# Regrouping the attention tail by step: the order of `attended` and `inverse` on the vector engine, the `out_done` wait in `weigh`, and the placement of the filler projections

A Trainium2 kernel in raw Bass, reviewed for correctness before it was run.

## The reference

~~~python
import math
import jax, jax.numpy as jnp
from jax import lax
import numpy as np
D_MODEL = 1024
BATCH = 1
SEQ = 1024
DEPTH = 2
A_HEADS = 8
A_HEAD_DIM = 64
A_WIDTH = A_HEADS * A_HEAD_DIM
IDX_HEADS = 8
IDX_DIM = 64
TOPK_MAX = 256
Q_BLOCK = 128
REL_BUCKETS = 32
REL_MAX_DIST = 128
B_HEADS = 4
B_KEY_DIM = 64
B_VAL_DIM = 128
B_KEY_WIDTH = B_HEADS * B_KEY_DIM
B_VAL_WIDTH = B_HEADS * B_VAL_DIM
GATE_RANK = 16
GATE_NORMALIZER = 16.0
GLA_CHUNK = 64
LRU_WIDTH = D_MODEL
LRU_BLOCKS = 4
LRU_BLOCK_DIM = LRU_WIDTH // LRU_BLOCKS
CONV_WIDTH = 4
LRU_C = 8.0
EPS = 1e-6
N_EVEN = (DEPTH + 1) // 2
N_ODD = DEPTH // 2
EVEN_SPLIT_SIZES = (
    A_WIDTH, A_WIDTH, A_WIDTH, A_WIDTH,
    IDX_HEADS * IDX_DIM, IDX_DIM, IDX_HEADS,
    B_KEY_WIDTH, B_KEY_WIDTH, B_VAL_WIDTH,
    B_VAL_WIDTH, GATE_RANK,
)
EVEN_IN = sum(EVEN_SPLIT_SIZES)
MIX_WIDTH_EVEN = A_WIDTH + B_VAL_WIDTH
kernel_name = "hybrid_dsa_gla_rglru_sandwich"
def split_points(sizes):
    pts, acc = [], 0
    for sz in sizes[:-1]:
        acc += sz
        pts.append(acc)
    return pts
def rmsnorm(x, w):
    xf = x.astype(jnp.float32)
    y = xf * lax.rsqrt(jnp.mean(xf * xf, axis=-1, keepdims=True) + EPS)
    return (y * w.astype(jnp.float32)).astype(x.dtype)
def t5_bucket(rel):
    n = jnp.maximum(rel, 0)
    max_exact = REL_BUCKETS // 2
    nf = jnp.maximum(n, 1).astype(jnp.float32)
    large = max_exact + (jnp.log(nf / max_exact) / math.log(REL_MAX_DIST / max_exact)
                         * (REL_BUCKETS - max_exact)).astype(jnp.int32)
    large = jnp.minimum(large, REL_BUCKETS - 1)
    return jnp.where(n < max_exact, n, large)
def dsa_attention(q, k, v, q_idx, k_idx, w_idx, rel_table):
    b, s, h, dh = q.shape
    topk = min(TOPK_MAX, s // 4)
    nblk = s // Q_BLOCK
    key_pos = jnp.arange(s)
    def to_blocks(t):
        return jnp.moveaxis(t.reshape(b, nblk, Q_BLOCK, *t.shape[2:]), 1, 0)
    def block_fn(args):
        qb, qib, wb, blk = args
        q_pos = blk * Q_BLOCK + jnp.arange(Q_BLOCK)
        causal = key_pos[None, :] <= q_pos[:, None]
        il = jnp.einsum('bthd,bsd->bths', qib, k_idx).astype(jnp.float32) * IDX_DIM ** -0.5
        score = jnp.einsum('bth,bths->bts', wb.astype(jnp.float32), jax.nn.relu(il))
        score = jnp.where(causal[None], score, -jnp.inf)
        _, idx = lax.top_k(score, topk)
        valid = idx <= q_pos[None, :, None]
        k_sel = jax.vmap(lambda kk, ii: kk[ii])(k, idx)
        v_sel = jax.vmap(lambda vv, ii: vv[ii])(v, idx)
        bias = rel_table[t5_bucket(q_pos[None, :, None] - idx)].astype(jnp.float32)
        logits = jnp.einsum('bthd,btkhd->bthk', qb, k_sel).astype(jnp.float32) * dh ** -0.5
        logits = logits + jnp.moveaxis(bias, -1, -2)
        logits = jnp.where(valid[:, :, None, :], logits, -jnp.inf)
        p = jax.nn.softmax(logits, axis=-1).astype(v.dtype)
        return jnp.einsum('bthk,btkhd->bthd', p, v_sel)
    outs = lax.map(block_fn, (to_blocks(q), to_blocks(q_idx), to_blocks(w_idx),
                              jnp.arange(nblk)))
    return jnp.moveaxis(outs, 0, 1).reshape(b, s, h, dh)
def gla_chunked(q, k, v, log_a):
    b, s, h, dk = q.shape
    dv = v.shape[-1]
    c = GLA_CHUNK
    n = s // c
    f32 = jnp.float32
    def chunk(t):
        return t.astype(f32).reshape(b, n, c, h, t.shape[-1])
    qc = chunk(q) * dk ** -0.5
    kc, vc, gc = chunk(k), chunk(v), chunk(log_a)
    G = jnp.cumsum(gc, axis=2)
    G_last = G[:, :, -1:]
    q_dec = qc * jnp.exp(G)
    k_dec = kc * jnp.exp(-G)
    k_tail = kc * jnp.exp(G_last - G)
    A = jnp.einsum('bnihd,bnjhd->bnhij', q_dec, k_dec)
    mask = jnp.tril(jnp.ones((c, c), dtype=bool))
    A = jnp.where(mask, A, 0.0)
    o_intra = jnp.einsum('bnhij,bnjhv->bnihv', A, vc)
    chunk_state = jnp.einsum('bnjhd,bnjhv->bnhdv', k_tail, vc)
    decay = jnp.exp(G_last[:, :, 0])
    def step(S, inp):
        d, u = inp
        return d[..., None] * S + u, S
    S0 = jnp.zeros((b, h, dk, dv), f32)
    _, S_prev = lax.scan(step, S0, (jnp.moveaxis(decay, 1, 0), jnp.moveaxis(chunk_state, 1, 0)))
    S_prev = jnp.moveaxis(S_prev, 0, 1)
    o_inter = jnp.einsum('bnihd,bnhdv->bnihv', q_dec, S_prev)
    return (o_intra + o_inter).reshape(b, s, h, dv)
def head_rmsnorm(o):
    of = o.astype(jnp.float32)
    return of * lax.rsqrt(jnp.mean(of * of, axis=-1, keepdims=True) + EPS)
def causal_dwconv(x, w, bias):
    s = x.shape[1]
    xp = jnp.pad(x, ((0, 0), (CONV_WIDTH - 1, 0), (0, 0)))
    y = xp[:, 0:s] * w[0]
    for j in range(1, CONV_WIDTH):
        y = y + xp[:, j:j + s] * w[j]
    return y + bias
def rglru(x, w_a, b_a, w_x, b_x, lam):
    b, s, w = x.shape
    xb = x.reshape(b, s, LRU_BLOCKS, LRU_BLOCK_DIM)
    r = jax.nn.sigmoid((jnp.einsum('bsnd,nde->bsne', xb, w_a).reshape(b, s, w) + b_a).astype(jnp.float32))
    i = jax.nn.sigmoid((jnp.einsum('bsnd,nde->bsne', xb, w_x).reshape(b, s, w) + b_x).astype(jnp.float32))
    log_a = -LRU_C * r * jax.nn.softplus(-lam.astype(jnp.float32))
    a = jnp.exp(log_a)
    mult = jnp.sqrt(-jnp.expm1(2.0 * log_a))
    u = mult * (i * x.astype(jnp.float32))
    def combine(e1, e2):
        a1, b1 = e1
        a2, b2 = e2
        return a1 * a2, a2 * b1 + b2
    _, hs = lax.associative_scan(combine, (a, u), axis=1)
    return hs.astype(x.dtype)
def setup_inputs(seed: int = 0) -> dict:
    key = jax.random.key(seed)
    ks = jax.random.split(key, 20)
    f32 = jnp.float32
    def nrm(k, shape, scale):
        return jax.random.normal(k, shape, f32) * scale
    u = jax.random.uniform(ks[16], (N_ODD, LRU_WIDTH), f32, 0.9, 0.999)
    a0 = u ** (1.0 / LRU_C)
    return {
        'x': nrm(ks[0], (BATCH, SEQ, D_MODEL), 1.0),
        'rel_bias': nrm(ks[1], (REL_BUCKETS, A_HEADS), 0.2),
        'pre_norm': 1.0 + nrm(ks[2], (DEPTH, D_MODEL), 0.05),
        'post_norm': 1.0 + nrm(ks[3], (DEPTH, D_MODEL), 0.05),
        'even_w_in': nrm(ks[4], (N_EVEN, D_MODEL, EVEN_IN), D_MODEL ** -0.5),
        'even_gate_w2': nrm(ks[5], (N_EVEN, GATE_RANK, B_KEY_WIDTH), GATE_RANK ** -0.5),
        'even_gate_b2': nrm(ks[6], (N_EVEN, B_KEY_WIDTH), 0.1),
        'even_w_out': nrm(ks[7], (N_EVEN, MIX_WIDTH_EVEN, D_MODEL), MIX_WIDTH_EVEN ** -0.5),
        'odd_w_in': nrm(ks[8], (N_ODD, D_MODEL, 2 * LRU_WIDTH), D_MODEL ** -0.5),
        'odd_conv_w': nrm(ks[9], (N_ODD, CONV_WIDTH, LRU_WIDTH), CONV_WIDTH ** -0.5),
        'odd_conv_b': nrm(ks[10], (N_ODD, LRU_WIDTH), 0.02),
        'odd_w_a': nrm(ks[11], (N_ODD, LRU_BLOCKS, LRU_BLOCK_DIM, LRU_BLOCK_DIM), LRU_BLOCK_DIM ** -0.5),
        'odd_b_a': nrm(ks[12], (N_ODD, LRU_WIDTH), 0.02),
        'odd_w_x': nrm(ks[13], (N_ODD, LRU_BLOCKS, LRU_BLOCK_DIM, LRU_BLOCK_DIM), LRU_BLOCK_DIM ** -0.5),
        'odd_b_x': nrm(ks[14], (N_ODD, LRU_WIDTH), 0.02),
        'odd_lambda': jnp.log(a0) - jnp.log1p(-a0),
        'odd_w_out': nrm(ks[15], (N_ODD, LRU_WIDTH, D_MODEL), LRU_WIDTH ** -0.5),
    }
def reference(x, rel_bias, pre_norm, post_norm, even_w_in, even_gate_w2, even_gate_b2,
              even_w_out, odd_w_in, odd_conv_w, odd_conv_b, odd_w_a, odd_b_a, odd_w_x,
              odd_b_x, odd_lambda, odd_w_out):
    b, s, _ = x.shape
    even_pts = split_points(EVEN_SPLIT_SIZES)
    for layer in range(DEPTH):
        h = rmsnorm(x, pre_norm[layer])
        if layer % 2 == 0:
            e = layer // 2
            proj = h @ even_w_in[e]
            (aq, ak, av, ag, iq, ik, iw, bq, bk, bv, bg, blr) = jnp.split(proj, even_pts, axis=-1)
            a_out = dsa_attention(
                aq.reshape(b, s, A_HEADS, A_HEAD_DIM),
                ak.reshape(b, s, A_HEADS, A_HEAD_DIM),
                av.reshape(b, s, A_HEADS, A_HEAD_DIM),
                iq.reshape(b, s, IDX_HEADS, IDX_DIM), ik,
                iw * IDX_HEADS ** -0.5, rel_bias)
            a_out = a_out.reshape(b, s, A_WIDTH) * jax.nn.silu(ag)
            gate_logit = (blr @ even_gate_w2[e] + even_gate_b2[e]).astype(jnp.float32)
            log_a = jax.nn.log_sigmoid(gate_logit) / GATE_NORMALIZER
            g_out = gla_chunked(
                bq.reshape(b, s, B_HEADS, B_KEY_DIM),
                bk.reshape(b, s, B_HEADS, B_KEY_DIM),
                bv.reshape(b, s, B_HEADS, B_VAL_DIM),
                log_a.reshape(b, s, B_HEADS, B_KEY_DIM))
            g_out = head_rmsnorm(g_out).reshape(b, s, B_VAL_WIDTH).astype(x.dtype) * jax.nn.silu(bg)
            mix = jnp.concatenate([a_out, g_out], axis=-1) @ even_w_out[e]
        else:
            o = layer // 2
            proj = h @ odd_w_in[o]
            xr, g = jnp.split(proj, [LRU_WIDTH], axis=-1)
            xr = causal_dwconv(xr, odd_conv_w[o], odd_conv_b[o])
            hr = rglru(xr, odd_w_a[o], odd_b_a[o], odd_w_x[o], odd_b_x[o], odd_lambda[o])
            mix = (hr * jax.nn.silu(g)) @ odd_w_out[o]
        x = x + rmsnorm(mix, post_norm[layer])
    return x
_drawn_inputs = setup_inputs
def setup_inputs(seed=0):
    import zlib
    import numpy as np
    out = dict(_drawn_inputs(seed))
    spreads = {}
    factors = {'rel_bias': 3.087, 'odd_b_a': 22.387, 'odd_b_x': 8.0}
    for name, (base, spread) in spreads.items():
        noise = np.random.default_rng([zlib.crc32(name.encode()), seed]).standard_normal(out[name].shape)
        drawn = base * np.exp(spread * noise) if base else spread * noise
        out[name] = __import__('jax').numpy.asarray(drawn.astype(out[name].dtype))
    for name, factor in factors.items():
        out[name] = (out[name] * factor).astype(out[name].dtype)
    return out
~~~

## The kernel before

This version passed the check below.

Parts that the change does not touch are left out, as marked.

~~~python
from contextlib import ExitStack, contextmanager
from itertools import zip_longest
import numpy as np
import concourse.bass as bass
from concourse import mybir
F32 = mybir.dt.float32
F32R = mybir.dt.float32r
BF16 = mybir.dt.bfloat16
I32 = mybir.dt.int32
ALU = mybir.AluOpType
ACT = mybir.ActivationFunctionType
P = 128
T = 1024
D = 1024
NT = T // P
KD = D // P
HALF = 512
A_HEADS, A_DIM = 8, 64
PAIRS = A_HEADS // 2
TOPK = 256
B_HEADS, B_KEY, B_VAL = 4, 64, 128
CHUNK = 64
NCH = T // CHUNK
RANK = 16
BUCKETS, MAX_DIST = 32, 128
NEAR = 2 * P
LRU_BLOCKS = 4
EPS = 1e-6
LRU_C = 8.0
NEG = -3.0e38
AQ, AK, AV, AG = 0, 512, 1024, 1536
IQ, IK, BQ, BV, BG, BLR = 2048, 2560, 2632, 3144, 3656, 4168
IW_BLR_AT = 96
QBS = list(range(TOPK // P, NT))
GROUPS = ([2, 5, 7], [3, 4, 6])
COL = {qb: n for n, qb in enumerate(GROUPS[0] + GROUPS[1])}
BITS = 31
LOGIT_SCALE = (A_DIM ** -0.5, 1.0)
# ... lines 39 to 56 left out
def build(nc, x, rel_bias, pre_norm, post_norm, even_w_in, even_gate_w2, gate_b2, even_w_out,
          odd_w_in, odd_channels, odd_w_a, odd_w_x, odd_w_out, near_buckets, out):
    ctx = ExitStack()
    KB = 1024
    BASE = 16512
# ... lines 62 to 65 left out
    def dram(name, shape):
        return nc.dram_tensor(name, shape, F32).ap()
    def sem(name):
        return ctx.enter_context(nc.semaphore(name))
# ... lines 70 to 115 left out
    SM = R1 + 40 * KB + 256
# ... lines 117 to 189 left out
    ps = ctx.enter_context(nc.psum_tensor("ps", [P, 8, HALF], F32))
# ... lines 191 to 198 left out
    C_BQK, C_BV, C_AG, C_BG, C_AV, C_PAIR, C_WOE, C_ODD, C_WOO = 4, 8, 12, 16, 20, 24, 32, 40, 56
    def dst_slot(c):
        return c % 2 if C_AV <= c < C_WOE else c % 4
    Q_IQ, Q_MIX, Q_IW, Q_BQK, Q_BV, Q_AG, Q_BG, Q_GATE, Q_AV, Q_PAIR = 0, 8, 10, 11, 19, 35, 43, 51, 55, 71
# ... lines 203 to 210 left out
            return Q_AG + 2 * (c - C_AG) + 2
        return Q_AV + NT * ((c - C_AV) // 2 + 1)
    small_in = sem("small_in")
    x_in = [sem("x_in0"), sem("x_in1")]
    raw_in = [sem("raw_in0"), sem("raw_in1")]
    mixed_in, mixed_pad, mixed_hi, mixed_lo = sem("mixed_in"), sem("mixed_pad"), sem("mixed_hi"), sem("mixed_lo")
    w_hi, w_lo = sem("w_hi"), sem("w_lo")
    const_done = sem("const_done")
    rms_ready, h_ready, h_turned, hh_done, hl_done = (sem(n) for n in ("rms_ready", "h_ready", "h_turned", "hh_done", "hl_done"))
    proj_full, proj_high, proj_free = sem("proj_full"), sem("proj_high"), sem("proj_free")
    bias_sum, bias_row, bias_out = sem("bias_sum"), sem("bias_row"), sem("bias_out")
    ik_twice = sem("ik_twice")
    sc_full, relu_done, acc_done, diag_done, upper_done = (sem(n) for n in ("sc_full", "relu_done", "acc_done", "diag_done", "upper_done"))
    mask_ready, mask_low, near_base = sem("mask_ready"), sem("mask_low"), sem("near_base")
    gate_out = [sem("gate_out0"), sem("gate_out1")]
    w2_in = sem("w2_in")
    gla_const, ln_ready, cum_ready, exp_ready, decs_ready = (sem(n) for n in ("gla_const", "ln_ready", "cum_ready", "exp_ready", "decs_ready"))
    kn_full, kn_ready, att_full, att_ready, u_full, st_ready, o_full, o_out, gla_norm, gla_scaled = (
        sem(n) for n in ("kn_full", "kn_ready", "att_full", "att_ready", "u_full", "st_ready", "o_full", "o_out", "gla_norm", "gla_scaled"))
    gla_root, upper_used = sem("gla_root"), sem("upper_used")
    gla_out = [sem("gla_out0"), sem("gla_out1")]
    near_in = [sem(f"near_in{i}") for i in range(4)]
    near_ready = sem("near_ready")
    s_full, s_masked, max_ready, exp_done = ([sem(f"{n}{e}") for e in range(2)] for n in ("s_full", "s_masked", "max_ready", "exp_done"))
    turn_full, turn_out, pv_done, out_done = sem("turn_full"), sem("turn_out"), sem("pv_done"), sem("out_done")
    gt_in = [sem("gt_in0"), sem("gt_in1")]
    g_back_in, sig_done, silu_done, mixT_full, mix_done = (sem(n) for n in ("g_back_in", "sig_done", "silu_done", "mixT_full", "mix_done"))
    row_in, units_begun = sem("row_in"), sem("units_begun")
    ms_hi, ms_lo, mix_full, post_rms, post_done, x1_ready = (sem(n) for n in ("ms_hi", "ms_lo", "mix_full", "post_rms", "post_done", "x1_ready"))
    x1_in, x1_out = [sem("x1_in0"), sem("x1_in1")], [sem("x1_out0"), sem("x1_out1")]
    rms1_ready, h1_ready, h1_turned, h1h_done, h1l_done = (sem(n) for n in ("rms1_ready", "h1_ready", "h1_turned", "h1h_done", "h1l_done"))
    par_in, lam_1, lam_3 = sem("par_in"), sem("lam_1"), sem("lam_3")
    gw_in, gw_hi, gw_lo, gw_used = sem("gw_in"), sem("gw_hi"), sem("gw_lo"), sem("gw_used")
    xr_ready, conv_done, xch_done, xcl_done = sem("xr_ready"), sem("conv_done"), sem("xch_done"), sem("xcl_done")
    odd_full, xr_pad, sgg_done, silu_g_done = sem("odd_full"), sem("xr_pad"), sem("sgg_done"), sem("silu_g_done")
    gate_full, gate_sig, decay_done, tanh_done, ratio_done, mult_done, y_done = (
        sem(n) for n in ("gate_full", "gate_sig", "decay_done", "tanh_done", "ratio_done", "mult_done", "y_done"))
    x2_in, o2_out = [sem("x2_in0"), sem("x2_in1")], [sem("o2_out0"), sem("o2_out1")]
    ys_hi, ys_lo, mix2_full, post2_rms, post2_done, x2_ready = (sem(n) for n in ("ys_hi", "ys_lo", "mix2_full", "post2_rms", "post2_done", "x2_ready"))
    dve_step, act_step, pool_step, pe_step = sem("dve_step"), sem("act_step"), sem("pool_step"), sem("pe_step")
    S_BANK = [2, 4]
    IX_BANK = [2, 4, 6]
    TURN_BANK = [1, 6]
    def PAIR_BANK(p, f):
        return (0, 7)[f % 2] if p == 0 else 0
    def keys(qb):
        return max(NEAR, (qb + 1) * P)
    NW = PAIRS * NT
    STEPS = NW + 1
    UNITS, TURNS, units_at, turns_of = [], [], [], []
    for a in range(STEPS):
        units_at.append([])
        for e in range(2):
            if 0 <= a - e < NW:
                p, qb = divmod(a - e, NT)
                units_at[-1].append(len(UNITS))
                turns_of.append([])
                for first in range(0, qb + 1, 4):
                    turns_of[-1].append(len(TURNS))
                    TURNS.append((len(UNITS), first, min(4, qb + 1 - first)))
                UNITS.append((p, e, qb))
    NU, NG = len(UNITS), len(TURNS)
    def nth(u):
        p, e, qb = UNITS[u]
        return p * NT + qb
    def turns_at(a):
        return [g for u in units_at[a] for g in turns_of[u]] if 0 <= a < STEPS else []
    def unit_of(n, e):
        return UNITS.index((n // NT, e, n % NT))
    def buffer_of(u):
        p, e, qb = UNITS[u]
        return (nth(u) + e) % 2 * 2 + e
    def filler(a):
        p, i = divmod(a, NT)
        return [(p + 1, (2 * i + n) // 4, (2 * i + n) % 4) for n in range(2)] if p + 1 < PAIRS else []
    block = ctx.enter_context(nc.Block())
    @block.sync
    def _(sp):
        def load_raw(c):
            if c >= 2:
                sp.wait_ge(w_lo, c - 1)
            starts = {0: IQ, C_BQK: BQ, C_BV: BV, C_AG: AG, C_BG: BG, C_AV: AV}
            if c < C_PAIR:
                at_col = starts[c // 4 * 4] + c % 4 * P
                src = w_even[:, :, at_col:at_col + P]
            elif c < C_WOE:
                at_col = (AQ, AK)[c % 2] + (c - C_PAIR) // 2 * P
                src = w_even[:, :, at_col:at_col + P]
            elif c < C_ODD or c >= C_WOO:
                k = c - (C_WOE if c < C_ODD else C_WOO)
                w = even_w_out if c < C_ODD else odd_w_out
                sp.dma_start(raw_row[:, c % 2, :], w[0, k * P:(k + 1) * P, :]).then_inc(raw_in[c % 2], 16)
                return
            else:
                n, j = divmod(c - C_ODD, 4)
                at_col = j // 2 * D + (2 * n + j % 2) * P
                src = w_odd[:, :, at_col:at_col + P]
            sp.dma_start(raw[:, c % 2, :, :], src).then_inc(raw_in[c % 2], 16)
        def load_x(t):
            if t >= 2:
                sp.wait_ge(h_ready, t - 1)
            sp.dma_start(xt0[:, t % 2, :], x[0, t * P:(t + 1) * P, :]).then_inc(x_in[t % 2], 16)
        sp.dma_start(wpre0[:, :], row(pre_norm[0])).then_inc(small_in, 16)
        load_x(0)
        load_x(1)
        load_raw(0)
        load_raw(1)
        for t in range(2, NT):
            load_x(t)
        sp.dma_start(rawm[:, :, 0:BQ - IK], w_even[:, :, IK:BQ]).then_inc(mixed_in, 16)
        sp.dma_start(rawm[:, :, IW_BLR_AT:IW_BLR_AT + RANK], w_even[:, :, BLR:BLR + RANK]).then_inc(mixed_in, 16)
        sp.wait_ge(bias_row, 1)
        sp.dma_start(bias_d, brow[:, :].unsqueeze(1).to_broadcast([A_HEADS, P, 3 * P])).then_inc(bias_out, 16)
        for c in range(4):
            load_raw(c + 2)
        sp.wait_ge(proj_free, Q_IW)
        sp.dma_start(ikH[64:P, :].bitcast(F32), ikH[0:64, :].bitcast(F32)).then_inc(ik_twice, 16)
        sp.dma_start(ikL[64:P, :].bitcast(F32), ikL[0:64, :].bitcast(F32)).then_inc(ik_twice, 16)
        sp.wait_ge(mixed_lo, 1)
        sp.dma_start(w2[IW_BLR_AT:IW_BLR_AT + RANK, :, :], even_gate_w2[0].rearrange("r (a c) -> r a c", a=2)).then_inc(w2_in, 16)
        for c in range(6, C_AG + 3):
            load_raw(c)
        for c in range(C_AG, C_AV):
            for hf in range(2):
                sp.wait_ge(proj_free, Q_AG + 2 * (c - C_AG) + hf + 1)
                sp.dma_start(gate_d[c - C_AG, :, hf * HALF:(hf + 1) * HALF], gst[:, hf, :]).then_inc(gate_out[hf], 16)
            if c + 3 < C_AV + 2:
                load_raw(c + 3)
        load_raw(C_AV + 2)
        load_raw(C_AV + 3)
        load_raw(C_PAIR)
        load_raw(C_PAIR + 1)
        for t in range(NT):
            sp.wait_ge(gla_scaled, t + 1)
            sp.dma_start(gla_d[t * P:(t + 1) * P, :], g_st[:, t % 2, :]).then_inc(gla_out[t % 2], 16)
        sp.dma_start(odd_par, odd_channels).then_inc(par_in, 16)
        def load_near(p):
            for e in range(2):
                if p >= 2:
                    sp.wait_ge(near_ready, UNITS.index((p - 2, e, NT - 1)) + 1)
                sp.dma_start(near[:, p % 2 * 2 + e, :], bass.AP(tensor=bias_d.tensor, offset=(2 * p + e) * P * 3 * P + P - 1,
                                                                ap=[[3 * P - 1, P], [1, NEAR]])).then_inc(near_in[p % 2 * 2 + e], 16)
# ... lines 353 to 366 left out
        load_raw(C_ODD + 1)
        sp.wait_ge(out_done, NU)
        sp.dma_start(g_back[:, :, :], gla_d.rearrange("(t p) n -> p t n", p=P)).then_inc(g_back_in, 16)
        sp.dma_start(wpost[:, :], row(post_norm[0])).then_inc(row_in, 16)
# ... lines 371 to 376 left out
        for t in range(NT + 2):
            if t < NT:
# ... lines 379 to 381 left out
                sp.dma_start(xt1[:, t % 2, :], x[0, t * P:(t + 1) * P, :]).then_inc(x1_in[t % 2], 16)
            if t >= 1 and t - 1 < NT:
                u = t - 1
                sp.wait_ge(x1_ready, u + 1)
# ... lines 386 to 389 left out
        def load_gates(n):
            for g, w in enumerate((odd_w_a, odd_w_x)):
                sp.dma_start(gw_raw[:, g, :, :], w[0, n].rearrange("(k p) e -> p k e", p=P)).then_inc(gw_in, 16)
        load_gates(0)
# ... lines 394 to 414 left out
    def _(pool):
# ... lines 416 to 437 left out
        low(5)
        for n, qb in enumerate(QBS):
            pool.wait_ge(acc_done, A_HEADS * (n + 1))
            diag = score_of(qb)[:, qb * P:(qb + 1) * P]
# ... lines 442 to 489 left out
        def near_bias(u):
            p, e, qb = UNITS[u]
            w = min(NEAR, (qb + 1) * P)
            pool.wait_ge(near_in[p % 2 * 2 + e], 16 * (p // 2 + 1))
            if e:
                pool.wait_ge(s_masked[0], nth(u) + 1)
            elif p:
                pool.wait_ge(s_masked[1], nth(u) - NT + 1)
            dst = mask_of(qb)[:, (qb + 1) * P - w:]
            pool.tensor_tensor(dst, nearm[:, qb, NEAR - w:NEAR], near[:, p % 2 * 2 + e, NEAR - w:NEAR], ALU.add).then_inc(near_ready, 1)
        low(C_PAIR + 2)
        near_bias(0)
        for a in range(1, STEPS):
            for u in units_at[a]:
                near_bias(u)
            p, i = divmod(a, NT)
            if a == 1:
                low(C_PAIR + 3)
            if i == 6 and p + 2 < PAIRS:
                low(C_PAIR + 2 * p + 4)
            if i == 1 and 1 <= p < PAIRS - 1:
                low(C_PAIR + 2 * p + 3)
            if 25 <= a < 33:
# ... lines 513 to 549 left out
    def _(act):
# ... lines 551 to 715 left out
        def exponent(u):
            p, e, qb = UNITS[u]
            i, w = buffer_of(u), (qb + 1) * P
            act.wait_ge(max_ready[e], nth(u) + 1)
            act.activation(prob[:, i, 0:w], prob[:, i, 0:w], ACT.Exp, bias=nmx[:, i:i + 1],
                           accum_out=lsum[:, i:i + 1]).then_inc(exp_done[e], 1)
        def copy_turned(g):
            m = TURNS[g][2]
            act.wait_ge(turn_full, g + 1)
            if g >= 2:
                act.wait_ge(pv_done, g - 1)
            act.activation(pT[:, g % 2, 0:m * P], ps[:, TURN_BANK[g % 2], 0:m * P], ACT.Copy).then_inc(turn_out, 1)
        for f in range(4):
            split_pair(0, f)
            if f >= 2:
                high_pair(C_PAIR + f)
        for a in range(STEPS + 1):
            p, i = divmod(a, NT)
            if a >= 2 and a % 2 == 0 and (a - 2) // NT + 1 < PAIRS:
                split_pair((a - 2) // NT + 1, (a - 2) % NT // 2)
            before = [turns_of[u] for u in units_at[a - 1]] if a else []
            now = units_at[a] if a < STEPS else []
            for n in range(2):
                if n < len(before):
                    for g in before[n]:
                        copy_turned(g)
                if n < len(now):
                    exponent(now[n])
            if i == 6 and p + 2 < PAIRS:
                high_pair(C_PAIR + 2 * p + 4)
            if i == 0 and 1 <= p < PAIRS - 1:
                high_pair(C_PAIR + 2 * p + 3)
            if 25 <= a < 33:
# ... lines 749 to 783 left out
        def gates_of(n, j):
            J = 2 * n + j
# ... lines 786 to 880 left out
    def _(dve):
# ... lines 882 to 955 left out
        for g in range(2):
            for qb in GROUPS[g]:
                count(qb, cand_f[:, COL[qb]:COL[qb] + 1], ALU.is_ge, cnt, True)
            dve.wait_ge(dve_step, steps.n)
        for first, end, upper in ((0, BITS - 1 - 16, True), (BITS - 1 - 16, BITS - 1, False)):
            with rounds(dve, end - first, (steps, 10)) as i:
                for g in range(2):
                    settle(g, bass.ds(i + first, 1), True)
                    for qb in GROUPS[g]:
                        count(qb, cand_f[:, COL[qb]:COL[qb] + 1], ALU.is_ge, cnt, upper)
# ... lines 966 to 1024 left out
                        rows = slice(64 * e, 64 * e + 64)
                        ins = dve.scalar_tensor_tensor(state[rows, (c + 1) % 4, pr, :], state[rows, c % 4, pr, :],
                                                       decay[rows, pr, c:c + 1],
                                                       ps[rows, 6 + c % 2, pr * 2 * B_VAL + e * B_VAL:pr * 2 * B_VAL + (e + 1) * B_VAL],
                                                       ALU.mult, ALU.add)
                ins.then_inc(st_ready, 1)
            if t < len(QBS):
                make_mask(QBS[t])
            if t >= 2:
                norm_of(t - 2)
        norm_of(NT - 2)
        norm_of(NT - 1)
        dve.wait_ge(lam_1, 1)
        own(dve.tensor_scalar(lam_p, lam_e, 2.0, None, ALU.add))
        own(dve.reciprocal(lam_p, lam_p))
        own(dve.tensor_tensor(lam_e, lam_e, lam_p, ALU.mult))
        own(dve.tensor_tensor(lam_z, lam_e, lam_e, ALU.mult))
        own(dve.tensor_scalar(lam_p, lam_z, 1.0 / 17, 1.0 / 15, ALU.mult, ALU.add))
        for d in (13, 11, 9, 7, 5, 3, 1):
            own(dve.tensor_tensor(lam_p, lam_p, lam_z, ALU.mult))
            own(dve.tensor_scalar(lam_p, lam_p, 1.0 / d, None, ALU.add))
        own(dve.scalar_tensor_tensor(lam_p, lam_p, 2.0, lam_e, ALU.mult, ALU.mult))
        own(dve.tensor_scalar(lam_n, lam, -1.0, 0.0, ALU.mult, ALU.max))
        own(dve.tensor_tensor(lam_p, lam_p, lam_n, ALU.add))
        own(dve.tensor_scalar(lam_n, lam_p, -LRU_C, None, ALU.mult))
        dve.tensor_scalar(lam_p, lam_p, LRU_C, None, ALU.mult).then_inc(lam_3, 1)
        def low_pair_result(p, f):
            hf, j = divmod(f, 2)
            cols = slice(hf * HALF, (hf + 1) * HALF)
            dve.wait_ge(proj_high, Q_IW + 4 * p + f + 1)
            dve.scalar_tensor_tensor(qkL[p % 2][:, j, cols], ps[:, PAIR_BANK(p, f), :], LOGIT_SCALE[j], qkH[p % 2][:, j, cols].bitcast(F32),
                                     ALU.mult, ALU.subtract).then_inc(proj_free, 1)
        def masked(u):
            p, e, qb = UNITS[u]
            i, w = buffer_of(u), (qb + 1) * P
            banks, wb = pieces(w)
            b = S_BANK[e]
            dve.wait_ge(s_full[e], nth(u) + 1)
            dve.wait_ge(near_ready, u + 1)
            if nth(u) >= 2:
                dve.wait_ge(turn_full, turns_of[unit_of(nth(u) - 2, e)][-1] + 1)
            dve.tensor_tensor_reduce(out=prob[:, i, 0:w].rearrange("p (b w) -> p b w", b=banks),
                                     in0=ps[:, b:b + banks, 0:wb],
                                     in1=mask_of(qb).rearrange("p (b w) -> p b w", b=banks),
                                     scale=1.0, scalar=NEG, op0=ALU.add, op1=ALU.max,
                                     accum_out=mx[:, i:i + 1]).then_inc(s_masked[e], 1)
            dve.wait_ge(s_masked[e], nth(u) + 1)
            dve.tensor_scalar(nmx[:, i:i + 1], mx[:, i:i + 1], -1.0, None, ALU.mult).then_inc(max_ready[e], 1)
        def inverse(u):
            e, i = UNITS[u][1], buffer_of(u)
            dve.wait_ge(exp_done[e], nth(u) + 1)
            own(dve.reciprocal(rl[:, i:i + 1], lsum[:, i:i + 1]))
        def attended(u):
            p, e, qb = UNITS[u]
            i = buffer_of(u)
            dve.wait_ge(pv_done, turns_of[u][-1] + 1)
            cols = slice((2 * p + e) * A_DIM, (2 * p + e + 1) * A_DIM)
            dve.tensor_scalar(a_nat[:, qb, cols], ps[:, 7, e * A_DIM:(e + 1) * A_DIM],
                              rl[:, i:i + 1], None, ALU.mult).then_inc(out_done, 1)
        for f in range(4):
            low_pair_result(0, f)
        for hf in range(2):
            dve.wait_ge(gla_out[hf], 8 * NT)
        for a in range(STEPS + 2):
            n0, n1 = a, a - 1
            if n0 < NW:
                masked(unit_of(n0, 0))
            if 0 <= n0 - 1 < NW:
                inverse(unit_of(n0 - 1, 0))
            if 0 <= n1 - 2 < NW:
                attended(unit_of(n1 - 2, 1))
            if 0 <= n1 < NW:
                masked(unit_of(n1, 1))
            if 0 <= n1 - 1 < NW:
                inverse(unit_of(n1 - 1, 1))
            if 0 <= n0 - 1 < NW:
                attended(unit_of(n0 - 1, 0))
            if a >= 2 and a % 2 == 0 and (a - 2) // NT + 1 < PAIRS:
                low_pair_result((a - 2) // NT + 1, (a - 2) % NT // 2)
        for k in range(KD):
            dve.wait_ge(mixT_full, k + 1)
            dve.wait_ge(silu_done, k + 1)
            b = S_BANK[k % 2]
            dve.tensor_tensor(mixT[:, k, :].rearrange("p (b w) -> p b w", b=2), ps[:, b:b + 2, :],
                              sg[:, k % 2, :].rearrange("p (b w) -> p b w", b=2), ALU.mult).then_inc(mix_done, 1)
        dve.wait_ge(row_in, 32)
        def after(t, full_rms, xt, tmp, x_in_sems, posts, xs, wait_out=None):
            b = S_BANK[t % 2]
            dve.wait_ge(full_rms, t + 1)
            own(dve.reciprocal(rstd[:, t:t + 1], rms[:, t:t + 1]))
            if wait_out is not None:
                wait_out()
            dve.scalar_tensor_tensor(tmp[:, t % 2, :].rearrange("p (b w) -> p b w", b=2), ps[:, b:b + 2, :], rstd[:, t:t + 1],
                                     wpost[:, :].rearrange("p (b w) -> p b w", b=2), ALU.mult, ALU.mult).then_inc(posts, 1)
            dve.wait_ge(posts, t + 1)
            dve.wait_ge(x_in_sems[t % 2], 16 * (t // 2 + 1))
            dst = xt if wait_out is None else tmp
            dve.tensor_tensor(dst[:, t % 2, :], xt[:, t % 2, :], tmp[:, t % 2, :], ALU.add).then_inc(xs, 1)
        for t in range(NT + 1):
            if t < NT:
                after(t, post_rms, xt1, tmp1, x1_in, post_done, x1_ready)
                dve.wait_ge(rms1_ready, t + 1)
                own(dve.reciprocal(rstd[:, t:t + 1], rms[:, t:t + 1]))
                if t >= 2:
                    dve.wait_ge(h1_turned, t - 1)
                dve.scalar_tensor_tensor(hn1[:, t % 2, :], xt1[:, t % 2, :], rstd[:, t:t + 1], wpre1[:, :],
                                         ALU.mult, ALU.mult).then_inc(h1_ready, 1)
            if t:
                u = t - 1
                dve.wait_ge(h1h_done, u + 1)
                toks = slice(u * P, (u + 1) * P)
                for i in range(2):
                    ins = dve.tensor_tensor(h1L[i][:, :, toks], ps[:, 6 + i, :].rearrange("p (k n) -> p k n", n=P),
                                            h1H[:, 4 * i:4 * i + 4, toks].bitcast(F32), ALU.subtract)
                ins.then_inc(h1l_done, 1)
        dve.memset(xr[:, 0:3], 0.0).then_inc(xr_pad, 1)
        dve.wait_ge(mix_full, NT)
        def convolve(n, j):
            J = bass.ds(2 * n + j, 1)
            dve.wait_ge(xr_ready, 4 * n + 2 * j + 2)
            own(dve.tensor_scalar(xc[:, j, :], xr[:, 0:T], conv_w[:, J, 0], conv_b[:, J], ALU.mult, ALU.add))
            for i in range(1, 4):
                ins = dve.scalar_tensor_tensor(xc[:, j, :], xr[:, i:i + T], conv_w[:, J, i], xc[:, j, :], ALU.mult, ALU.add)
                if i < 3:
                    own(ins)
                else:
                    ins.then_inc(conv_done, 1)
        def split_and_silu(n):
            for j in range(2):
                dve.wait_ge(xch_done, 2 * n + j + 1)
                dve.tensor_tensor(xcL[:, j, :], xc[:, j, :], xcH[:, j, :].bitcast(F32), ALU.subtract).then_inc(xcl_done, 1)
            for j in range(2):
                for hf in range(2):
                    cols = slice(hf * HALF, (hf + 1) * HALF)
                    dve.wait_ge(sgg_done, 4 * n + 2 * j + hf + 1)
                    dve.tensor_tensor(silu_g[:, j, cols], ps[:, hf, :], silu_g[:, j, cols], ALU.mult).then_inc(silu_g_done, 1)
        def recur(n, j):
            dve.wait_ge(tanh_done, 2 * n + j + 1)
            own(dve.tensor_tensor(t_r[:, :], t_a[:, :], t_a[:, :], ALU.mult))
            dve.scalar_tensor_tensor(t_t[:, :], t_r[:, :], 1.0, t_t[:, :], ALU.add, ALU.mult).then_inc(ratio_done, 1)
            dve.wait_ge(gate_sig, 1 + 4 * n + 2 * j + 2)
            own(dve.tensor_tensor(t_i[:, :], t_i[:, :], xc[:, j, :], ALU.mult))
            dve.wait_ge(mult_done, 2 * n + j + 1)
            own(dve.tensor_tensor(t_i[:, :], t_i[:, :], t_r[:, :], ALU.mult))
# ... lines 1169 to 1189 left out
    def _(pe):
# ... lines 1191 to 1250 left out
        def side_by_side(products):
            last = [None, None]
            for pair in zip_longest(*products):
                for e, ins in enumerate(pair):
                    if ins is not None:
                        last[e] = ins
# ... lines 1257 to 1313 left out
                last.then_inc(att_full, 1)
                pe.wait_ge(kn_ready, t + 1)
                for cc in range(2):
                    c = 2 * t + cc
                    if c >= 2:
                        pe.wait_ge(st_ready, c - 1)
                    rows = slice(cc * CHUNK, (cc + 1) * CHUNK)
                    for pr in range(2):
                        last = pe.matmul(ps[:, 6 + cc, pr * NEAR:(pr + 1) * NEAR], kn[rows, t % 2, pr, :],
                                         bv[rows, t, pr * NEAR:(pr + 1) * NEAR], start=True, stop=True)
                    last.then_inc(u_full, 1)
            if t:
                u = t - 1
                pe.wait_ge(att_ready, u + 1)
                pe.wait_ge(st_ready, 2 * u + 1)
                if u >= 2:
                    pe.wait_ge(o_out, u - 1)
                for h in (0, 2, 1, 3):
                    cols = slice(h * B_VAL, (h + 1) * B_VAL)
                    rows = slice(h % 2 * 64, h % 2 * 64 + 64)
                    for cc in range(2):
                        c = 2 * u + cc
                        out_rows = slice(cc * CHUNK, (cc + 1) * CHUNK)
                        pe.matmul(ps[out_rows, 4 + u % 2, cols],
                                  bqk[rows, h // 2, c * CHUNK:(c + 1) * CHUNK], state[rows, c % 4, h // 2, :],
                                  start=True, stop=False)
                    last = pe.matmul(ps[:, 4 + u % 2, cols], att[:, u % 2, h, :], bv[:, u, cols], start=False, stop=True)
                    if h == 2:
                        own(last)
                last.then_inc(o_full, 1)
        def pair_part(p, f, part):
            hf, j = divmod(f, 2)
            if part == 0:
                pe.wait_ge(w_lo, C_PAIR + 2 * p + j + 1)
                back = 2 if p == 0 else 1
                pe.wait_ge(proj_free, Q_PAIR + 4 * p + f + 1 - back)
            last = weights_first(PAIR_BANK(p, f), (wH[:, j], wL[:, j]), hf, ks=range(2 * part, 2 * part + 2))
            if part == 3:
                last.then_inc(proj_full, 1)
        def head_logits(a):
            products = [iter(()), iter(())]
            for u in units_at[a]:
                p, e, qb = UNITS[u]
                pe.wait_ge(proj_free, Q_PAIR + 4 * p + (2 if qb < NT // 2 else 4))
                if nth(u):
                    pe.wait_ge(s_masked[e], nth(u))
                toks = slice(qb * P, (qb + 1) * P)
                h, l = qkH[p % 2], qkL[p % 2]
                products[e] = head_product(e, S_BANK[e], keys(qb), (h[:, 0, toks], l[:, 0, toks]), (h[:, 1, :], l[:, 1, :]))
            for e, ins in enumerate(side_by_side(products)):
                if ins is not None:
                    ins.then_inc(s_full[e], 1)
        def turn(g):
            u, first, m = TURNS[g]
            p, e, qb = UNITS[u]
            if first == 0:
                pe.wait_ge(exp_done[e], nth(u) + 1)
            if g >= 2:
                pe.wait_ge(turn_out, g - 1)
            for i in range(m):
                last = pe.transpose(ps[:, TURN_BANK[g % 2], i * P:(i + 1) * P],
                                    prob[:, buffer_of(u), (first + i) * P:(first + i + 1) * P], ident[:, :])
            last.then_inc(turn_full, 1)
        def weigh(g):
            u, first, m = TURNS[g]
            p, e, qb = UNITS[u]
            pe.wait_ge(turn_out, g + 1)
            if first == 0 and u:
                pe.wait_ge(out_done, u)
            for i in range(m):
                kb = first + i
                last = pe.matmul(ps[:, 7, 0:P], pT[:, g % 2, i * P:(i + 1) * P], v[:, kb, p * P:(p + 1) * P],
                                 start=kb == 0, stop=kb == qb)
            last.then_inc(pv_done, 1)
        for f in range(4):
            for part in range(4):
                pair_part(0, f, part)
        pe.wait_ge(proj_free, Q_PAIR + 4)
        for a in range(STEPS + 1):
            if a < STEPS:
                head_logits(a)
            parts = filler(a)
            for g in turns_at(a - 1):
                turn(g)
                if g:
                    weigh(g - 1)
                if parts and UNITS[TURNS[g][0]][1]:
                    pair_part(*parts.pop(0))
            for part in parts:
                pair_part(*part)
        weigh(NG - 1)
        pe.wait_ge(out_done, NU)
        for k in range(KD):
            if k == KD // 2:
                pe.wait_ge(g_back_in, 16)
            if k >= 2:
                pe.wait_ge(mix_done, k - 1)
            src = a_nat if k < KD // 2 else g_back
            kk = k % (KD // 2)
            for t in range(NT):
                last = pe.transpose(ps[:, S_BANK[k % 2] + t // 4, t % 4 * P:(t % 4 + 1) * P], src[:, t, kk * P:(kk + 1) * P], ident[:, :])
            last.then_inc(mixT_full, 1)
        pe.wait_ge(mix_done, KD)
        pe.wait_ge(w_lo, C_ODD)
        def out_tile(t, s, mh, ml, woh, wol, lo_done, freed, full):
            pe.wait_ge(lo_done, t + 1)
            if freed is not None:
                pe.wait_ge(freed, t - 1)
            for hf in range(2):
                cols = slice(hf * HALF, (hf + 1) * HALF)
                for k in range(KD):
                    last = three(ps[:, S_BANK[s] + hf, :], (mh[:, s, k, :], ml[:, s, k, :]), (woh[:, k, cols], wol[:, k, cols]), k, KD)
            last.then_inc(full, 1)
        def turn_h1(t, s):
            pe.wait_ge(h1_ready, t + 1)
            if not (isinstance(t, int) and t == 0):
                pe.wait_ge(h1l_done, t)
            for k in range(KD):
                last = pe.transpose(ps[:, 6 + k // 4, k % 4 * P:(k % 4 + 1) * P], hn1[:, s, k * P:(k + 1) * P], ident[:, :])
            last.then_inc(h1_turned, 1)
        even = (msH, msL, woH, woL, ms_lo)
        out_tile(0, 0, *even, None, mix_full)
        out_tile(1, 1, *even, None, mix_full)
        turn_h1(0, 0)
        with rounds(pe, (NT - 2) // 2) as i:
            for s in range(2):
                out_tile(2 * i + s + 2, s, *even, post_done, mix_full)
                turn_h1(2 * i + s + 1, 1 - s)
        turn_h1(NT - 1, 1)
        pe.sem_inc(odd_full, 5)
        pe.wait_ge(post_done, NT)
        pe.wait_ge(h1l_done, NT)
        with rounds(pe, LRU_BLOCKS) as n:
            for m in range(4):
                pe.wait_ge(w_lo, C_ODD + 4 * n + m + 1)
                for hf in range(2):
                    if m in (1, 2):
                        pe.wait_ge(xr_ready, 4 * n + 2 * m - 2 + hf + 1)
                    else:
                        pe.wait_ge(silu_g_done, 4 * n + (1 if m == 0 else 3) + hf)
                    weights_first(hf, (wH[:, m], wL[:, m]), hf, xs=(lambda k: h1H[:, k, :], lambda k: h1L[k // 4][:, k % 4, :])).then_inc(odd_full, 1)
            pe.wait_ge(xcl_done, 2 * n + 2)
            pe.wait_ge(gw_lo, n + 1)
            for j in range(2):
                for g in range(2):
                    if j == 1:
                        pe.wait_ge(gate_sig, 1 + 4 * n + g + 1)
                    else:
                        pe.wait_ge(gate_sig, 1 + 4 * n)
                    for hf in range(2):
                        cols = slice(hf * HALF, (hf + 1) * HALF)
                        for k in range(2):
                            last = three(ps[:, S_BANK[g] + hf, :],
                                         (gwH[:, g, k, j * P:(j + 1) * P], gwL[:, g, k, j * P:(j + 1) * P]),
# ... lines 1468 to 1477 left out
_WHOLE = ["x", "rel_bias", "pre_norm", "post_norm", "even_w_in", "even_gate_w2", "even_w_out", "odd_w_in",
# ... lines 1479 to 1502 left out
def kernel(**inputs):
# ... lines 1504 to 1508 left out
    for name, a in arrays.items():
        feeds[f"in_{name}"] = a
        args[name] = nc.dram_tensor(f"in_{name}", a.shape, mybir.dt.from_np(a.dtype), kind="ExternalInput").ap()
    args["out"] = nc.dram_tensor("out_0", (1, T, D), F32, kind="ExternalOutput").ap()
# ... lines 1513 to 1516 left out
~~~

## The change

The attention pipeline runs two units per step, one for each head of a pair. The change handles a step's units together: the vector engine evacuates both units of step a-2, then inverts both row sums of step a-1. The tensor engine waits for `out_done` once per step instead of once per unit. The first filler projection moves up behind the step's first turn, so the tensor engine has work while the softmax chain runs.

~~~diff
--- before.py
+++ after.py
@@ -274,8 +274,10 @@
         p, e, qb = UNITS[u]
         return p * NT + qb
     def turns_at(a):
         return [g for u in units_at[a] for g in turns_of[u]] if 0 <= a < STEPS else []
+    def step_of(u):
+        return nth(u) + UNITS[u][1]
     def unit_of(n, e):
         return UNITS.index((n // NT, e, n % NT))
     def buffer_of(u):
         p, e, qb = UNITS[u]
@@ -1088,18 +1090,14 @@
         for a in range(STEPS + 2):
             n0, n1 = a, a - 1
             if n0 < NW:
                 masked(unit_of(n0, 0))
-            if 0 <= n0 - 1 < NW:
-                inverse(unit_of(n0 - 1, 0))
-            if 0 <= n1 - 2 < NW:
-                attended(unit_of(n1 - 2, 1))
+            for u in units_at[a - 2] if a >= 2 else ():
+                attended(u)
             if 0 <= n1 < NW:
                 masked(unit_of(n1, 1))
-            if 0 <= n1 - 1 < NW:
-                inverse(unit_of(n1 - 1, 1))
-            if 0 <= n0 - 1 < NW:
-                attended(unit_of(n0 - 1, 0))
+            for u in units_at[a - 1] if 1 <= a <= STEPS else ():
+                inverse(u)
             if a >= 2 and a % 2 == 0 and (a - 2) // NT + 1 < PAIRS:
                 low_pair_result((a - 2) // NT + 1, (a - 2) % NT // 2)
         for k in range(KD):
             dve.wait_ge(mixT_full, k + 1)
@@ -1377,10 +1375,11 @@
         def weigh(g):
             u, first, m = TURNS[g]
             p, e, qb = UNITS[u]
             pe.wait_ge(turn_out, g + 1)
-            if first == 0 and u:
-                pe.wait_ge(out_done, u)
+            before = units_at[step_of(u) - 1][-1] + 1 if step_of(u) else 0
+            if first == 0 and u == before and u:
+                pe.wait_ge(out_done, before)
             for i in range(m):
                 kb = first + i
                 last = pe.matmul(ps[:, 7, 0:P], pT[:, g % 2, i * P:(i + 1) * P], v[:, kb, p * P:(p + 1) * P],
                                  start=kb == 0, stop=kb == qb)
@@ -1392,13 +1391,13 @@
         for a in range(STEPS + 1):
             if a < STEPS:
                 head_logits(a)
             parts = filler(a)
-            for g in turns_at(a - 1):
+            for n, g in enumerate(turns_at(a - 1)):
                 turn(g)
                 if g:
                     weigh(g - 1)
-                if parts and UNITS[TURNS[g][0]][1]:
+                if n == 0 and parts:
                     pair_part(*parts.pop(0))
             for part in parts:
                 pair_part(*part)
         weigh(NG - 1)
~~~

## The check

The check is the build for the chip, then a run in the instruction-level simulator with its race detector on. The run must end, and the outputs must be finite and agree with the reference within bounds. The ways it can end:

A. it passes
B. a data race: two accesses to the same memory (SBUF, PSUM or DRAM) that nothing orders, a PSUM bank conflict among them
C. a semaphore race: a wait that different increments can meet, or an increment or clear that is not ordered with a wait and can change what the wait sees
D. deadlock or hang: instructions wait on each other for ever, whether the build finds the cycle, the simulator stops, or the run times out
E. NaN or inf turns up in an output or on the way
F. wrong values: finite, but they differ from the reference by more than the check allows
G. a read of memory that was never written or still holds another tile's data, or an access out of bounds
H. the build refuses the kernel: no space, an operand or instruction that the hardware rules do not allow, or a check of the builder such as low-precision accumulation
I. the chip stops the program with an error

## The review, before the run

**PSUM bank 7 (highest risk).** `weigh` writes `ps[:, 7, 0:P]` for every unit, whatever `e` is. Its moving operand is `v[:, kb, p * P:(p + 1) * P]`, which covers both heads. All 128 columns are therefore rewritten each time, and `start=kb == 0` overwrites what was there. `attended` reads only `ps[:, 7, e * A_DIM:(e + 1) * A_DIM]`. The two units of a step thus share the whole region, not one half each.

The old `pe.wait_ge(out_done, u)` kept unit u from writing before every earlier unit had been read. The new condition `u == before` holds only for the first unit of a step, so the second unit has no wait on `out_done`.

Worked through with the first pair:
- Step 0 holds u0. Step 1 holds u1 = (p 0, e 0, qb 1) and u2 = (p 0, e 1, qb 0). Each has one turn: g0, g1, g2.
- For u2, `step_of` is 1 and `before` is `units_at[0][-1] + 1` = 1. Since 2 != 1, there is no wait.
- `weigh(g2)` runs in PE iteration 3, behind `head_logits(3)` and `turn(g3)`. It waits only for `turn_out` >= 3, which is ACT's copy from iteration 2.
- `attended(u1)` runs in DVE iteration 3, after `masked(unit_of(3, 0))`. It waits for `pv_done` >= 2, which covers `weigh(g0)` and `weigh(g1)` but not `weigh(g2)`.

No chain leads from that read to `weigh(g2)`, and none leads from `weigh(g2)` to the read. PE writes columns 0:128 of bank 7 while DVE may be reading columns 0:64. The Trainium skill's PSUM page also forbids a TensorE write and a VectorE read on one bank and quadrant at the same time, even at disjoint columns. Narrowing the matmul to 64 columns would therefore not cure the overlap.

The values suffer as well. When the second unit has several turns, its earlier `weigh` calls precede `head_logits(a)`, so they are ordered before `attended` of the first unit through `s_full` and `masked`. The first unit's columns are then already replaced by the other head's probabilities. Only the last `weigh` is unordered, but every step with two units has one.

**Across steps.** The first unit of a step waits for all units of earlier steps. DVE releases them at iteration a, and of the `weigh` calls they need only those PE has issued up to the one right behind its first turn of iteration a. This is safe.

**Deadlock.** The moved `pair_part` can wait for `low_pair_result` at the end of DVE iteration a. That iteration needs, among others, `head_logits(a)`, the last `weigh` of step a-2 and ACT iteration a-1. All come before `pair_part`, because `weigh(g - 1)` precedes it at n == 0. ACT copies wait for `turn_full` >= g+1 and, of the `weigh` calls, only for `pv_done` >= g-1. No cycle found.

**`rl`, `lsum`, `nmx`.** `inverse` of step a-2 runs at the end of iteration a-1, before `attended` in iteration a. The buffer index returns only two units later on the same head. `exponent` waits for `max_ready`, issued after the earlier `inverse`. Safe.

**`prob` reuse.** The `turn_full` wait in `masked` is unchanged and names turns PE issues by iteration a-1. Safe.

**Tail counts.** DVE runs a = 0..34. `inverse` covers `units_at[32]` at a = 33 and `attended` covers it at a = 34, so `out_done` reaches NU. PE issues the last `weigh` after the loop. Safe.

**Filler parts.** There are still two per iteration, in the same order. Bank 0 stays guarded by `proj_free`. Safe.

**Shapes, dtypes, uninitialised reads.** No operand changes, and bank 7 is written before each read.

The least trusted place is `if first == 0 and u == before and u:` beside the unchanged destination `ps[:, 7, 0:P]`. The race detector should report bank 7 before any comparison of outputs. If it missed the race, the outputs would be wrong.

Chances: A 2%, B 85%, C 1%, D 2%, E 0.5%, F 8%, G 0.5%, H 0.5%, I 0.5%.

Forecast: B

## The result

The version failed with a data race.

~~~text
PsumBankConflict: PSUM bank conflict (core 0): DVE READ(ps) and the earlier PE WRITE(ps) both use PSUM bank 7, partitions 0-31, and nothing orders them: the earlier instruction is PE instruction #2241 and engine DVE is only synchronized with PE instructions through #2236. Two engines may not access one 2048-byte PSUM bank within the same 32-partition quadrant at the same time, reads included and whether or not their bytes overlap (here partitions 0-127 on PE and 0-127 on DVE): the bank is one single-ported RAM per partition and the hardware does not arbitrate. On trn2 the NEFF runs to completion and NRT reports TRAINIUM_NC_ERROR_TYPE_PSUM_COLLISION (NRT_EXEC_COMPLETED_WITH_ERR, code 1004), a colliding read can return corrupted data and a colliding Activation or DVE write is mostly dropped; measured for every pairing of a PE write, an Activation read or write and a DVE read or write in one block, clean across quadrants and across banks. Order the two with a semaphore wait, or put them on different banks. (neuron-cc's scheduler fences such pairs, in a pass concourse does not run; Tile serializes the accesses to each PSUM bank.)
Prior Instruction I-6659 :  PE Matmult wait:S[turn_out]>=3 out=[dt.float32@ps_set+3584:[[4096, 128], [1, 128]]] in=[dt.float32@v_82_set:[[4096, 128], [1, 128]], dt.float32@pT_116_set:[[1024, 128], [1, 128]]] start_tensor_calc=True stop_tensor_calc=True tile_size=(128, 128) tile_position=(0, 0)  update:S[pv_done]++1
Current Instruction I-3194 : DVE TensorScalarPtr wait:S[pv_done]>=2 out=[dt.float32@a_nat_118_set+512:[[4096, 128], [1, 64]]] in=[dt.float32@ps_set+3584:[[4096, 128], [1, 64]], dt.float32@small_151_set+174:[[200, 128], [1, 1]]] op0=AluOpType.mult reverse0=False op1=AluOpType.bypass reverse1=False apply_transpose=False is_tensor_scalar_addr=False is_scalar_tensor_tensor=False is_tensor_tensor_scan=False negate_second_output=False  update:S[out_done]++1
~~~

## The repair

A later version passed the same check. Against the failing version:

~~~diff
--- before.py
+++ after.py
@@ -1073,21 +1073,21 @@
             dve.wait_ge(s_masked[e], nth(u) + 1)
             dve.tensor_scalar(nmx[:, i:i + 1], mx[:, i:i + 1], -1.0, None, ALU.mult).then_inc(max_ready[e], 1)
         def inverse(u):
             e, i = UNITS[u][1], buffer_of(u)
             dve.wait_ge(exp_done[e], nth(u) + 1)
             own(dve.reciprocal(rl[:, i:i + 1], lsum[:, i:i + 1]))
         def attended(u):
             p, e, qb = UNITS[u]
             i = buffer_of(u)
-            dve.wait_ge(pv_done, turns_of[u][-1] + 1)
+            dve.wait_ge(pv_done, turns_at(step_of(u))[-1] + 1)
             cols = slice((2 * p + e) * A_DIM, (2 * p + e + 1) * A_DIM)
-            dve.tensor_scalar(a_nat[:, qb, cols], ps[:, 7, e * A_DIM:(e + 1) * A_DIM],
+            dve.tensor_scalar(a_nat[:, qb, cols], ps[:, 7, e * (P + A_DIM):e * (P + A_DIM) + A_DIM],
                               rl[:, i:i + 1], None, ALU.mult).then_inc(out_done, 1)
         for f in range(4):
             low_pair_result(0, f)
         for hf in range(2):
             dve.wait_ge(gla_out[hf], 8 * NT)
         for a in range(STEPS + 2):
             n0, n1 = a, a - 1
             if n0 < NW:
                 masked(unit_of(n0, 0))
@@ -1375,19 +1375,19 @@
         def weigh(g):
             u, first, m = TURNS[g]
             p, e, qb = UNITS[u]
             pe.wait_ge(turn_out, g + 1)
             before = units_at[step_of(u) - 1][-1] + 1 if step_of(u) else 0
             if first == 0 and u == before and u:
                 pe.wait_ge(out_done, before)
             for i in range(m):
                 kb = first + i
-                last = pe.matmul(ps[:, 7, 0:P], pT[:, g % 2, i * P:(i + 1) * P], v[:, kb, p * P:(p + 1) * P],
+                last = pe.matmul(ps[:, 7, e * P:(e + 1) * P], pT[:, g % 2, i * P:(i + 1) * P], v[:, kb, p * P:(p + 1) * P],
                                  start=kb == 0, stop=kb == qb)
             last.then_inc(pv_done, 1)
         for f in range(4):
             for part in range(4):
                 pair_part(0, f, part)
         pe.wait_ge(proj_free, Q_PAIR + 4)
         for a in range(STEPS + 1):
             if a < STEPS:
                 head_logits(a)
~~~

## Which parts matter

Each of these was run through the same check:

- only the part of the repair at lines 1082 to 1084 (from `dve.wait_ge(pv_done, turns_of[u][-1] + 1)`) of the failing version: gave wrong values ("output 0 (1, 1024, 1024): relative error 1.970e-01 (under 2e-2 is asked for); farthest at (0, 0, 703): 2.7228283882141113 for -3.3554694652557373")
- only the part of the repair at lines 1384 to 1384 (from `last = pe.matmul(ps[:, 7, 0:P], pT[:, g % 2, i * P:(i + 1) * P], v[:, `) of the failing version: failed with a data race, as before

## Why

**Fault.** `weigh` writes the same 128 columns for both heads: `ps[:, 7, 0:P]`. The change removed the wait that kept a step's second unit off them until the first had been read. The new guard, `if first == 0 and u == before and u:`, is true only for the first unit of a step. `attended` still waits only for its own unit: `dve.wait_ge(pv_done, turns_of[u][-1] + 1)`.

**How the message comes about.** Step 0 holds u0. Step 1 holds u1 = (0, 0, 1) and u2 = (0, 1, 0). Each has one turn: g0, g1, g2.
- The PE instruction waits `S[turn_out]>=3`, which is g + 1 for g2. Its output `ps_set+3584` is 7 * 512, the start of bank 7, 128 columns wide. For u2, `before` is 1, so it has no wait on `out_done`.
- The DVE instruction waits `S[pv_done]>=2`, which is g1 + 1. It writes `a_nat_118_set+512`, that is qb 1, columns from 0. This is `attended(u1)`, reading columns 0:64 of bank 7.
- `weigh(g2)` makes `pv_done` 3, and DVE asks for 2. Nothing orders the two in either direction.

**Two faults in one place.** The bank is used by both engines without order, and the second unit overwrites the first unit's result. When the second unit has several turns, its earlier `weigh` calls mostly precede the read in a fixed order, so making the read wait for the last `weigh` does not by itself save the values.

**The repair.** The wait `turns_at(step_of(u))[-1] + 1` holds both reads of a step until its last `weigh`. The kept wait on `out_done` holds the next step's first `weigh` until both reads are done. PE and DVE then take turns on bank 7. The write to `e * P:(e + 1) * P` gives each unit its own columns. The read at `e * (P + A_DIM)` follows it: for e = 1, column 192 is 128 plus the 64 columns of the other head.

**What the part runs decide.** The `attended` lines alone got past the detector and gave wrong values. In that version the e = 0 reads from step 1 on see columns that the second unit has rewritten, and the e = 1 reads take columns 192:256, which `weigh` never writes. The run does not separate these two causes. The `weigh` line alone still failed with a data race, so separate columns of one bank do not by themselves cure the conflict. The wait cures the conflict, the columns cure the values, and this repair needs both.

The repair leaves the regrouped `inverse` and `attended` calls, the single `out_done` wait and the moved filler as they were, and that version passed.

**Putting back only the old `out_done` wait (not run).** With the new DVE order this should deadlock. Take step 5, whose second unit has qb 4 and two turns. PE issues that unit's first `weigh` in iteration 6, before `head_logits(7)`. It would wait for `attended` of the step's first unit. On DVE that call stands in iteration 7 behind `masked(unit_of(7, 0))`, which waits for `head_logits(7)`.

**Not settled.** The values the failing version would have produced, and a run with only the new wait and the old read columns, are not shown.

## On a chip

Yes. The Trainium skill's PSUM page reports that a TensorE write and a VectorE read overlapping in one bank and quadrant raise a collision error, let the run end with status 1004, and can give the reader wrong data; whether these two would meet in time on a chip is not shown. By the code, the first unit's columns are also replaced before they are read whenever the second unit's earlier `weigh` calls run first, which gives wrong values without any collision.

## The review in hindsight

The forecast was right. The deciding step was to see that `weigh` writes all 128 columns whatever `e` is, and then to evaluate the new guard for a step's second unit: "Since 2 != 1, there is no wait." The pair it worked out, `attended(u1)` with `pv_done` >= 2 against `weigh(g2)` with `turn_out` >= 3, is the pair in the tool message.

It also said that narrowing the matmul to 64 columns "would therefore not cure the overlap". The run with only the `weigh` line of the repair, which gives the two units disjoint columns, still failed with a data race, which agrees.

One statement is too broad: "Only the last `weigh` is unordered". It rests on `masked(unit_of(a, 0))` preceding `attended` in DVE iteration a. That call is skipped once `n0 < NW` is false, with NW = 32. In iteration 32, which evacuates step 30, the latest `s_full` seen by DVE comes from `head_logits(31)`, and PE issues that before every `weigh` of step 30. The second unit there has qb 5 and two turns, so both its `weigh` calls are unordered with the first unit's read. This does not affect the forecast.

## What to carry to other kernels

When waits per item are merged into one wait per group, list every buffer the items of a group share, and check that the reader waits for the group's last writer and the next group's first writer waits for the last reader. Treat a PSUM bank as one resource in this: disjoint columns still conflict, as the run with only the column change showed. Check values separately from order, because the run with only the `attended` lines satisfied the race detector and still gave wrong numbers.
